# Transformer forward pass with expert feed-forwards, gated convolution and four attentions

A Trainium2 kernel in raw Bass, and a series of changes to it. Each change is traced through the code, then its result is given.

The sync engine streams weights into four `RAW` slots, and the scalar and vector engines split each piece into high and low parts that the tensor engine multiplies into PSUM. Attention works on pairs of heads: the pool stages the queries of each half in `a.qs`, the tensor engine makes scores, the vector engine adds biases and takes the negated maximum, and the scalar engine takes the exponential. In the `na` attention the bias of a pair is loaded into `NB`, and the pool adds a mask to it before the vector engine reads it. Hand-written semaphores order all of this, with counts such as `a.unit0 + it * a.units` for units and `2 * (a.it0 + it)` for staged halves.

## The inputs

The reference program's inputs, by name, type and shape:

~~~text
x: float32 [1, 256, 1024]
meta_tokens: float32 [16, 1024]
emb_ln_g: float32 [1024]
emb_ln_b: float32 [1024]
rel_bias: float32 [32, 8]
w_in: float32 [2, 1024, 3840]
conv_dw: float32 [2, 31, 512]
conv_b: float32 [2, 512]
conv_ln_g: float32 [2, 512]
conv_ln_b: float32 [2, 512]
sinks: float32 [2, 8]
w_attn_proj: float32 [2, 512, 1024]
w_conv_proj: float32 [2, 512, 1024]
w_out: float32 [2, 1024, 1024]
ln1_g: float32 [2, 1024]
ln1_b: float32 [2, 1024]
ffn_w_gate: float32 [1, 1024, 2816]
ffn_w_up: float32 [1, 1024, 2816]
ffn_w_down: float32 [1, 2816, 1024]
router: float32 [1, 1024, 8]
moe_w_gate: float32 [1, 8, 1024, 1408]
moe_w_up: float32 [1, 8, 1024, 1408]
moe_w_down: float32 [1, 8, 1408, 1024]
ln2_g: float32 [2, 1024]
ln2_b: float32 [2, 1024]
c_2: float32 [1, 1024]
ctx_2: float32 [1, 256, 1024]
c_ctx_2: float32 [1024]
w_mod_2: float32 [2, 1024, 9216]
b_mod_2: float32 [2, 9216]
ln_g_2: float32 [2, 3, 1024]
ln_b_2: float32 [2, 3, 1024]
ffn_w_in_2: float32 [2, 2, 1024, 5632]
ffn_w_out_2: float32 [2, 2, 2816, 1024]
na_w_qkv_2: float32 [1, 1024, 3072]
na_w_o_2: float32 [1, 1024, 1024]
na_rpb_2: float32 [1, 16, 15, 31]
wa_w_qkv_2: float32 [1, 1024, 1536]
wa_w_o_2: float32 [1, 1024, 1024]
wa_sinks_2: float32 [1, 16]
~~~

## The kernel

This version passes the check below. Parts that the changes do not touch are left out, as marked.

~~~python
import math
from contextlib import ExitStack, nullcontext
import numpy as np
import concourse.bass as bass
import concourse.mybir as mybir
F32 = mybir.dt.float32
F32R = mybir.dt.float32r
U32 = mybir.dt.uint32
ACT = mybir.ActivationFunctionType
ALU = mybir.AluOpType
AX_X = mybir.AxisListType.X
P = 128
D = 1024
KC = D // P
NMETA, SEQ, CTX = 16, 256, 256
L1 = NMETA + SEQ
T2 = SEQ + CTX
TALL = L1 + CTX
DEPTH = 2
ALPHA = float((2 * DEPTH) ** 0.25)
EPS = 1e-5
HD = 64
SCALE = HD ** -0.5
D_EXP = 1408
KH = D_EXP // P
DOWN_CUT = 6
N_EXP = 8
CONVC = 512
KCV = CONVC // P
TAPS = 31
NBUCK = 32
NEG = -1e30
RAW_SLOTS = 4
PIECES = 2
PIECE_SLOTS = 4
PIECE_W = 1024
AHEAD = 2
BANK_SETS = 4
W_STEP = 2048
MOD_STEPS = 2 * 9 * D // 256
MOD_PER_EXPERT = MOD_STEPS // N_EXP
BW = 400
RPB_R, RPB_C = 15, 31
RPB_LEN = 16 * RPB_R * RPB_C
C_ID, C_PERM, C_COS, C_SIN = 0, 128, 256, 512
C_NAM, C_WAM, C_IOTA, C_END = 768, 832, 1344, 1352
V_EMB = 0
V_LN1 = 16
V_LN2 = V_LN1 + 32
V_B = V_LN2 + 32
V_CLN = V_B + 96
V_CB = V_CLN + 16
V_DW = V_CB + 8
V_BM = V_DW + 2 * KCV * TAPS
V_END = V_BM + 144
def shape_constants():
# ... lines 57 to 72 left out
    c[:, C_NAM:C_NAM + 64] = np.tile(np.where(seen, 0.0, NEG), (2, 1))
# ... lines 74 to 103 left out
    def piece(self, i, s, h):
        return self.p0 + PIECES * s + h + i * self.pieces
    def piece_slot(self, s, h):
        return (PIECES * s + h) % PIECE_SLOTS
    def evacs(self, kind, i, s):
        if kind == "d":
            return self.d0 + self.kinds[:s].count("d") + i * self.kinds.count("d")
        return self.a0 + s - self.kinds[:s].count("d") + i * (self.n - self.kinds.count("d"))
    def loads(self, i, s):
        r = s % RAW_SLOTS
        per = len(range(r, self.n, RAW_SLOTS))
        return self.raw0[r] + s // RAW_SLOTS + 1 + i * per
    def behind(self, r):
        phases = [p for p in (self if self.n_iter > 1 else None, self.prev) if p is not None]
        return min(p.n - 1 - max(x for x in range(p.n) if x % RAW_SLOTS == r) for p in phases)
# ... lines 119 to 124 left out
    def raw_user(self, i, s):
        if s >= RAW_SLOTS:
            return self.piece(i, s - RAW_SLOTS, PIECES - 1) + 1
        return self.piece(i, 0, 0) - PIECES * self.behind(s % RAW_SLOTS)
# ... lines 129 to 143 left out
def plan():
    ph = {}
    prev = None
    full, down = [W_STEP] * KH, [D_EXP] * KC
    def add(name, n_iter, kinds, cols=None):
        nonlocal prev
        prev = ph[name] = Phase(name, prev, n_iter, kinds, cols or [W_STEP] * len(kinds), name == "fb1")
# ... lines 151 to 172 left out
    def __init__(self, sem):
        self.sem, self.n, self.off = sem, 0, 0
    def inc(self, ins, by=1):
        self.n += by
        ins.then_inc(self.sem, by)
        return ins
    @property
    def value(self):
        return self.n + self.off
def build(nc, ins, out, upto=99):
    ph = plan()
    ctx = ExitStack()
    with ctx:
        def sb(name, shape, dt=F32, where=None):
            return (where or ctx).enter_context(nc.sbuf_tensor(name, shape, dt))
        def sem(name):
            return ctx.enter_context(nc.semaphore(name))
        RAW = sb("RAW", [P, RAW_SLOTS, W_STEP])
        WH = [sb(f"WH{h}", [P, PIECE_W], F32R) for h in range(PIECE_SLOTS)]
        WL = [sb(f"WL{h}", [P, PIECE_W], F32R) for h in range(PIECE_SLOTS)]
        H = sb("H", [P, KC, TALL])
        UH = sb("UH", [P, KC, TALL], F32R)
        UL = sb("UL", [P, KC, TALL], F32R)
        TMP = sb("TMP", [P, 4, T2])
        MLD = TMP[0:MOD_STEPS, 0:2, :].rearrange("p a (b n) -> p (a b) n", b=2)
        STD = sb("STD", [P, T2])
        RSTD = sb("RSTD", [P, T2])
        CST = sb("CST", [P, C_END])
        VEC = sb("VEC", [P, V_END])
        MOD = sb("MOD", [P, 2, MOD_STEPS, 2])
        RT = sb("RT", [P, KC, N_EXP])
        CC = sb("CC", [P, KC, 2])
        SCF = sb("SCF", [P, KC, 2])
        ONES = sb("ONES", [P, P])
        ONESC = sb("ONESC", [P, P])
        EPST = sb("EPST", [P, 1])
# ... lines 209 to 212 left out
        NM = sb("NM", [P, 4])
        NMX = sb("NMX", [P, 4])
        DEN = sb("DEN", [P, 4])
        ESK = sb("ESK", [P, 4])
        RDEN = sb("RDEN", [P, 4])
        LG = sb("LG", [P, 2, 8])
        MX8 = sb("MX8", [P, 2, 8])
        IX8 = sb("IX8", [P, 2, 8], U32)
        IXF = sb("IXF", [P, 2, 8])
        OH1 = sb("OH1", [P, 2, 8])
        OH2 = sb("OH2", [P, 2, 8])
        GT = sb("GT", [P, 2, 4])
        with ExitStack() as region:
            HIDH = sb("HIDH", [P, KH, T2], F32R, region)
            HIDL = sb("HIDL", [P, KH, T2], F32R, region)
            SILHT = sb("SILHT", [P, 4, T2], where=region)
            CB = sb("CB", [P, N_EXP, SEQ], where=region)
            SC4 = sb("SC4", [P, KC, 32, 4], F32R, region)
            MROW = sb("MROW", [4, 2, 256], where=region)
        SIL, HT = SILHT[:, 0:2, :], SILHT[:, 2:4, :]
        CBB = SILHT[:, :, :].rearrange("p a b -> p (a b)").rearrange("p (t e c) -> p t e c", t=2, e=N_EXP)
        with ExitStack() as region:
            QKV = sb("QKV", [P, 24, T2], where=region)
            NB = sb("NB", [P, 2, 2, SEQ], where=region)
# ... lines 237 to 240 left out
        with ExitStack() as region:
            SG = sb("SG", [P, 16, L1], where=region)
            HPAD = sb("HPAD", [P, KCV, TAPS - 1 + L1], where=region)
            CONV = sb("CONV", [P, KCV, L1], where=region)
# ... lines 245 to 249 left out
            OHT = sb("OHT", [NBUCK + 1, 2 * BW], where=region)
            BROW = sb("BROW", [8, 2 * BW], where=region)
            RB = sb("RB", [NBUCK + 1, 8], where=region)
# ... lines 253 to 255 left out
            with ExitStack() as sub:
                MIXH = sb("MIXH", [P, KC, L1], F32R, sub)
                MIXL = sb("MIXL", [P, KC, L1], F32R, sub)
        PS = [ctx.enter_context(nc.psum_tensor(f"PS{b}", [P, 512], F32)) for b in range(8)]
        bias_rows = nc.dram_tensor("bias_rows", (8, 2, P, BW), F32, kind="Internal").ap()
        rpb_rows = nc.dram_tensor("rpb_rows", (64, RPB_LEN), F32, kind="Internal").ap()
        mod_rows = nc.dram_tensor("mod_rows", (4, MOD_STEPS, 256), F32, kind="Internal").ap()
        na_bias = nc.dram_tensor("na_bias", (8, 2, 64, 2, 2, SEQ), F32, kind="Internal").ap()
        IDENT = CST[:, C_ID:C_ID + P]
# ... lines 265 to 291 left out
        s_dve = sem("s_dve")
        s_sc = sem("s_sc")
        s_sb = sem("s_sb")
        s_ex = sem("s_ex")
        s_tp = sem("s_tp")
        s_pt = sem("s_pt")
        s_pv = sem("s_pv")
        s_o = sem("s_o")
        s_ot = sem("s_ot")
        s_ath = sem("s_ath")
        s_atl = sem("s_atl")
        s_zero = sem("s_zero")
        s_stq = sem("s_stq")
        s_vt = sem("s_vt")
        s_vs = sem("s_vs")
        s_nbd = [sem(f"s_nbd{h}") for h in range(2)]
        s_nb = sem("s_nb")
        s_rpb = sem("s_rpb")
        s_nas = sem("s_nas")
        s_brow = sem("s_brow")
        s_browd = sem("s_browd")
        s_b1 = sem("s_b1")
        s_cv = sem("s_cv")
        s_mix = sem("s_mix")
        s_mixh = sem("s_mixh")
        s_mixl = sem("s_mixl")
        s_rt = sem("s_rt")
        s_gate = sem("s_gate")
# ... lines 320 to 328 left out
        U_BEFORE = ["win0", "ffn", "win1", "moe", "fa0", "naqkv", "fb0", "fa1", "waqkv", "fb1"]
        U_IDX = {n: k for k, n in enumerate(U_BEFORE)}
        S_BEFORE = ["ffn", "moe", "fa0", "naqkv", "fb0", "fa1", "waqkv", "fb1"]
        S_IDX = {n: k for k, n in enumerate(S_BEFORE)}
        LNS = ["emb", "cv0", "a0", "b0", "cv1", "a1", "b1", "2a0", "2n0", "2b0", "2a1", "2n1", "2b1"]
        LN_IDX = {n: k for k, n in enumerate(LNS)}
# ... lines 335 to 338 left out
        UM_IDX = {n: k for k, n in enumerate(["fa0", "naqkv", "fb0", "fa1", "waqkv", "fb1"])}
# ... lines 340 to 354 left out
        def pairs_of_heads(eng, a, count):
            if a.name == "b0":
                return [nullcontext(i) for i in range(count)]
            return [eng.Fori(0, count)]
# ... lines 359 to 400 left out
        def bounds(p, s, h):
            if p.cols[s] == W_STEP:
                return h * PIECE_W, (h + 1) * PIECE_W
            return (0, DOWN_CUT * P) if h == 0 else (DOWN_CUT * P, D_EXP)
        def multiplied(eng, p, i, s):
            eng.wait_ge(s_pc, p.piece(i, s, PIECES - 1) + 1)
        def unit_of(a, u):
            half, qt = divmod(u, len(a.qts))
            k0, nk = a.keys[qt]
            tiles = [j for j, (c, n) in enumerate(a.vt) if c >= k0 and c + n <= k0 + nk]
            return half, qt, k0, nk, tiles
        def freed(a, it, u, ring):
            base = a.unit0 + it * a.units
            if u >= ring:
                return base + u - ring + 1
            return base - a.units + max(v for v in range(a.units) if v % ring == u) + 1
        def later_unit(a, it, u, more):
            if u < a.units:
                return it, u
            return (it + 1, u - a.units) if more else None
        def reach(eng, sm, value):
            if not (isinstance(value, int) and value <= 0):
                eng.wait_ge(sm, value)
        def vec(col, n=1):
            return VEC[:, col:col + n]
        def mod(layer, idx, c, s):
            t = layer * 72 + idx * KC + c
            return MOD[:, s, t // 2, t % 2:t % 2 + 1]
        STREAM = [(NMETA, SEQ), (L1, CTX)]
        @block.sync
        def _(sp):
            def load(p, i, s, src):
                if not (p.prev is None and s < RAW_SLOTS):
                    sp.wait_ge(s_lo, p.raw_user(i, s))
                sp.dma_start(RAW[:, s % RAW_SLOTS, 0:p.cols[s]], src).then_inc(s_raw[s % RAW_SLOTS], 16)
            def straight(name, w, k0=0):
                p = ph[name]
                for s in range(p.n):
                    load(p, 0, s, w[k0 + s])
            def experts(name, e0, with_mod=False):
                p = ph[name]
                def body(i):
                    s = 0
                    for k in range(KH):
                        load(p, i, s, ins["w_gu"][i + e0, k])
                        s += 1
                        if with_mod and k < MOD_PER_EXPERT:
                            load(p, i, s, ins["w_mod"][i * MOD_PER_EXPERT + k])
                            s += 1
                    for m in range(KC):
                        load(p, i, s, ins["w_dn"][i + e0, m])
                        s += 1
                iterate(sp, p, body)
            def bias_tiles(layer):
                if layer == 0:
                    sp.wait_ge(s_brow, 4)
                    for v in range(2):
                        row = BROW[:, v * BW:(v + 1) * BW].rearrange("h (a w) -> h a w", a=1)
                        sp.dma_start(bias_rows[:, v], row.to_broadcast([8, P, BW])).then_inc(s_browd, 16)
                    sp.wait_ge(s_browd, 32)
                else:
                    sp.wait_ge(s_pc, ph["win1"].p0)
                for q, (q0, nq) in enumerate(((0, NMETA), (NMETA, P), (NMETA + P, P))):
                    nk = q0 + nq
                    pieces = [(0, 0, NMETA)] + ([(1, NMETA, nk - NMETA)] if q else [])
                    for v, k0, n in pieces:
                        src = bass.AP(tensor=bias_rows.tensor, offset=v * P * BW + L1 - q0 + k0,
                                      ap=[[BW - 1, nq], [2 * P * BW, 8], [1, n]])
                        sp.dma_start(B1[q][0:nq, :, k0:k0 + n], src).then_inc(s_b1, 16)
            for i in range(DEPTH):
                if i == 0:
# ... lines 472 to 485 left out
            for i in range(DEPTH):
                experts(f"fa{i}", 2 + N_EXP + 4 * i)
                if i == 0:
                    p = ph["naqkv"]
                    with sp.Fori(0, p.n_iter) as it:
                        for s in range(4):
                            load(p, it, s, ins["w_na"][it * 4 + s])
                else:
                    straight("waqkv", ins["w_wa"])
                straight(f"wo{i}", ins["w_o"][i])
                if i == 0:
                    a = atts["na"]
                    sp.wait_ge(s_nas, 16 * 64)
                    sp.wait_ge(s_pc, ph["naqkv"].p0)
                    with sp.Fori(0, a.inner) as it:
                        for half in range(2):
                            sp.wait_ge(s_sb, a.unit0 + it * a.units - a.units + half * len(a.qts) + 2)
                            sp.dma_start(NB[:, :, half, :], na_bias[it][:, :, :, half, :].rearrange("r q a k -> (r q) a k"))\
                                .then_inc(s_nbd[half], 16)
                experts(f"fb{i}", 2 + N_EXP + 4 * i + 2)
            sp.wait_ge(s_ln, LN_BASE["2b1"] + KC)
            sp.dma_start(out, H[:, :, NMETA:L1]).then_inc(s_out, 16)
            sp.wait_ge(s_out, 16)
        @block.gpsimd
        def _(pool):
            pool.memset(ONES[:, :], 1.0 / D).then_inc(s_ms, 1)
            pool.memset(ONESC[:, :], 1.0 / CONVC).then_inc(s_ms, 1)
            pool.memset(EPST[:, :], EPS).then_inc(s_ms, 1)
            pool.dma_start(rpb_rows, ins["na_rpb"].to_broadcast([64, RPB_LEN])).then_inc(s_rpb, 16)
            pool.wait_ge(s_rpb, 16)
            for qr in range(4):
                for h in range(16):
                    src = bass.AP(tensor=rpb_rows.tensor,
                                  offset=h * RPB_R * RPB_C + (7 - qr) * RPB_C + 15,
                                  ap=[[RPB_LEN - 1, 64], [RPB_C, 4], [1, 64]])
                    dst = na_bias[h // 2, qr % 2, :, qr // 2, h % 2, :].rearrange("q (r k) -> q r k", r=4)
                    pool.dma_start(dst, src).then_inc(s_nas, 16)
            def stage_queries(a, it, half, src, c0, n):
                reach(pool, s_sc, a.unit0 + it * a.units - (0 if half else a.units // 2))
                r = slice(HD * half, HD * half + HD)
                pool.tensor_copy(a.qs[r, half, 0:n], src[r, bass.ds(it, 1), c0:c0 + n]
                                 .rearrange("p a t -> p (a t)")).then_inc(s_stq, 1)
            for i in range(DEPTH):
                if i == 1:
                    pool.wait_ge(s_pc, ph["win1"].p0)
                    pool.wait_ge(s_stq, 2 * atts["b1"].it0)
                pool.memset(HPAD[:, :, 0:TAPS - 1], 0.0).then_inc(s_ms, 1)
                a = atts[f"b{i}"]
                pool.memset(QS1[:, :, :], 0.0).then_inc(s_zero, 1)
                pool.wait_ge(s_eva, ph[f"win{i}"].evacs("a", 0, 3))
                pool.wait_ge(s_zero, i + 1)
                for loop in pairs_of_heads(pool, a, a.inner):
                    with loop as it:
                        for half in range(2):
                            stage_queries(a, it, half, Q1, 0, L1)
            a = atts["na"]
            pool.wait_ge(s_evd, ph["naqkv"].d0)
            pool.wait_ge(s_stq, 2 * a.it0)
            pool.memset(QS2[:, :, :], 0.0).then_inc(s_zero, 1)
            pool.wait_ge(s_eva, ph["naqkv"].evacs("a", 3, 0))
            pool.wait_ge(s_zero, 3)
            with pool.Fori(0, a.inner) as it:
                for half in range(2):
                    pool.wait_ge(s_nbd[half], (it + 1) * 16)
                    pool.wait_ge(s_stq, 2 * (a.it0 + it) + half)
                    mask = CST[:, C_NAM:C_NAM + 64].rearrange("p (a k) -> p a k", a=1).to_broadcast([P, 4, 64])
                    for qt in range(2):
                        nbv = NB[:, qt, half, :].rearrange("p (r k) -> p r k", r=4)
                        last = pool.tensor_tensor(nbv, nbv, mask, ALU.add)
                    last.then_inc(s_nb, 1)
                    pool.wait_ge(s_nb, 2 * it + half + 1)
                    stage_queries(a, it, half, QKV, 0, T2)
            a = atts["wa"]
            pool.wait_ge(s_evd, ph["waqkv"].d0)
            pool.wait_ge(s_stq, 2 * a.it0)
            pool.memset(QS2[:, :, :], 0.0).then_inc(s_zero, 1)
            pool.wait_ge(s_rope, 10)
            pool.wait_ge(s_zero, 4)
            for grp in range(a.groups):
                with pool.Fori(0, a.inner) as i:
                    for half in range(2):
                        stage_queries(a, i + grp * a.inner, half, QKV, 0, SEQ)
        @block.tensor
        def _(pe):
            def piece_product(p, i, s, h, groups, arrives=None):
                pe.wait_ge(s_lo, p.piece(i, s, h) + 1)
                slot = p.piece_slot(s, h)
                order = [(g, x) for g in range(len(groups)) for x in range(len(groups[g][1]))]
                if arrives:
                    order.sort(key=lambda gx: gx[1])
                for g, x in order:
                    ps, terms, opens, closes = groups[g]
                    if arrives and g == 0:
                        pe.wait_ge(arrives[0], arrives[1][x])
                    col, mh, ml = terms[x]
                    wh, wl = WH[slot][:, col:col + P], WL[slot][:, col:col + P]
                    pe.matmul(ps, wh, mh, start=opens and x == 0, stop=False)
                    pe.matmul(ps, wh, ml, start=False, stop=False)
                    last = pe.matmul(ps, wl, mh, start=False, stop=closes and x == len(terms) - 1)
                last.then_inc(s_pc, 1)
            def begin(p, i, s):
                if s >= BANK_SETS or p.n_iter > 1:
                    kind, count = p.bank_user(i, s)
                    pe.wait_ge(s_evd if kind == "d" else s_eva, count)
# ... lines 590 to 614 left out
            def chunks(t, c0, n):
                return lambda k: t[:, k, c0:c0 + n]
            def experts(name, c0, n):
                p = ph[name]
                all_evacuated(p)
                def body(i):
                    s = 0
                    for k in range(KH):
                        pair_step(p, i, s, chunks(UH, c0, n), chunks(UL, c0, n), U_IDX[name] if k == 0 else None)
                        s += 1
                        if p.kinds[s] == "a":
                            mod_step(p, i, s)
                            s += 1
                    for m in range(KC):
                        begin(p, i, s)
                        for h, ks in enumerate((range(DOWN_CUT), range(DOWN_CUT, KH))):
                            terms = [((k - ks[0]) * P, HIDH[:, k, 0:n], HIDL[:, k, 0:n]) for k in ks]
                            made = (s_hidl, [HID_BASE[name] + k + 1 + i * KH for k in ks]) if m == 0 else None
                            piece_product(p, i, s, h, [(PS[2 * (s % BANK_SETS)][:, 0:n], terms, h == 0, h == 1)], made)
                        s += 1
                iterate(pe, p, body)
            def straight(name, c0, n, u=True, ranges=None, xh=UH, xl=UL):
                p = ph[name]
                all_evacuated(p)
                for s in range(p.n):
                    cc, nn = ranges[s] if ranges else (c0, n)
                    pair_step(p, 0, s, chunks(xh, cc, nn), chunks(xl, cc, nn), U_IDX[name] if u and s == 0 else None)
            def norm(name, src, ones, c0, n, waits):
                b0, cs = LN_BASE[name], (KCV if name.startswith("cv") else KC)
                for sm, v in waits:
                    pe.wait_ge(sm, v)
                for c in range(cs):
                    last = pe.matmul(PS[0][:, 0:n], ones[:, :], src[:, c, c0:c0 + n], start=(c == 0), stop=(c == cs - 1))
                last.then_inc(s_mean, 1)
                for c in range(cs):
                    pe.wait_ge(s_sq, b0 + c + 1)
                    last = pe.matmul(PS[1][:, 0:n], ones[:, :], TMP[:, c % 4, 0:n], start=(c == 0), stop=(c == cs - 1))
                    last.then_inc(s_sqf, 1)
            def attention(name):
                a = atts[name]
                def values():
                    for v, src in enumerate(a.vsrc):
                        if v >= 2:
                            pe.wait_ge(s_vs, a.kv0 + v - 1)
                        for j, (c, nt) in enumerate(a.vt):
                            last = pe.transpose(PS[3 + v % 2][0:nt, j * P:(j + 1) * P], src[:, c:c + nt], IDENT)
                        last.then_inc(s_vt, 1)
                def scores(it, u, grp):
                    half, qt, k0, nk, _ = unit_of(a, u)
                    q0, nq = a.qts[qt]
                    if qt == 0:
                        pe.wait_ge(s_stq, 2 * (a.it0 + it) + half + 1)
                    reach(pe, s_ex, freed(a, it, u, 3))
                    pe.matmul(PS[u % 3][0:nq, 0:nk], a.qs[:, half, q0:q0 + nq], a.keysof(it, grp, k0, nk),
                              start=True, stop=True).then_inc(s_sc, 1)
                def turn(it, u):
                    half, qt, k0, nk, tiles = unit_of(a, u)
                    nq = a.qts[qt][1]
                    pe.wait_ge(s_ex, a.unit0 + it * a.units + u + 1)
                    reach(pe, s_pt, freed(a, it, u, 2))
                    for x, j in enumerate(tiles):
                        c, nt = a.vt[j]
                        last = pe.transpose(PS[3 + u % 2][0:nt, x * P:x * P + nq],
                                            a.sbf[0:nq, u % 4, c - k0:c - k0 + nt], IDENT[0:nq, 0:nq])
                    last.then_inc(s_tp, 1)
                def times_values(it, u, grp):
                    half, qt, k0, nk, tiles = unit_of(a, u)
                    nq = a.qts[qt][1]
                    reach(pe, s_o, freed(a, it, u, 2))
                    pe.wait_ge(s_pt, a.unit0 + it * a.units + u + 1)
                    for x, j in enumerate(tiles):
                        nt = a.vt[j][1]
# ... lines 687 to 690 left out
                def pair(i, grp, more):
                    it = i + grp * a.inner
                    for u in range(a.units):
# ... lines 694 to 697 left out
                        times_values(it, u, grp)
                    pe.wait_ge(s_o, a.unit0 + it * a.units + a.units)
                    reach(pe, s_atl, a.it0 + it)
                    for q, (q0, nq) in enumerate(a.qts):
# ... lines 702 to 718 left out
            for i in range(DEPTH):
# ... lines 720 to 725 left out
                all_evacuated(p)
                pe.wait_ge(s_atl, atts[f"b{i}"].it0 + 4)
                pe.wait_ge(s_ul, KC * (U_IDX["win0" if i == 0 else "win1"] + 1))
                pe.wait_ge(s_mixl, (KCV + KC) * i + KCV)
# ... lines 730 to 767 left out
            for i in range(DEPTH):
# ... lines 769 to 779 left out
                else:
# ... lines 781 to 789 left out
                    attention("wa")
                pe.wait_ge(s_atl, atts["na" if i == 0 else "wa"].it0 + 8)
                straight(f"wo{i}", NMETA, nb, False)
                norm(f"2n{i}", H, ONES, NMETA, nb, [(s_evd, ph[f"wo{i}"].evacs("d", 0, 4))])
# ... lines 794 to 796 left out
        def _(act):
            for dst, src in ((CST[:, :], ins["consts"]), (VEC[:, :], ins["vectors"]), (OHT[:, :], ins["onehot"]),
                             (RB[0:NBUCK, :], ins["rel_bias"]), (RB[NBUCK:NBUCK + 1, :], ins["neg_row"]),
                             (RT[:, :, :], ins["router"]), (CC[:, :, :], ins["cond"])):
                act.dma_start(dst, src).then_inc(s_const, 16)
            for l in range(2):
                act.dma_start(SK1[:, l, :], ins["sinks"][l:l + 1, :].to_broadcast([P, 8])).then_inc(s_const, 16)
            act.dma_start(SK2[:, :], ins["sinks_2"].to_broadcast([P, 16])).then_inc(s_const, 16)
            act.dma_start(H[:, :, 0:L1], ins["tokens"]).then_inc(s_x, 16)
            act.dma_start(H[:, :, L1:TALL], ins["ctx"]).then_inc(s_x, 16)
# ... lines 807 to 814 left out
            def ahead(p, i, s, pieces=range(PIECES)):
                later = p.step_ahead(i, s)
                for h in pieces if later else ():
                    high(*later, h)
            def norm(name, src, dst, gcol, c0, n, func=ACT.Identity):
                b0, cs = LN_BASE[name], (KCV if name.startswith("cv") else KC)
                for c in range(cs):
                    act.wait_ge(s_xc, b0 + c + 1)
                    if b0 + c >= 4:
                        act.wait_ge(s_sqf, b0 + c - 3)
                    act.activation(TMP[:, c % 4, 0:n], src[:, c, c0:c0 + n], ACT.Square).then_inc(s_sq, 1)
                act.wait_ge(s_sqf, b0 + cs)
                act.activation(STD[:, 0:n], PS[1][:, 0:n], ACT.Sqrt, bias=EPST[:, 0:1]).then_inc(s_std, 1)
# ... lines 828 to 846 left out
            def experts(name, n):
                p = ph[name]
                def body(i):
                    s = 0
                    for k in range(KH):
                        ahead(p, i, s, (0,))
                        multiplied(act, p, i, s)
                        if k >= 2:
                            act.wait_ge(s_hidl, HID_BASE[name] + k - 1 + i * KH)
                        act.activation(SIL[:, k % 2, 0:n], PS[2 * (s % BANK_SETS)][:, 0:n], ACT.Silu).then_inc(s_sil, 1)
                        if k < KH - 1:
                            ahead(p, i, s, (1,))
                        act.wait_ge(s_evd, p.evacs("d", i, s + 1))
                        act.activation(HIDH[:, k, 0:n], HT[:, k % 2, 0:n], ACT.Copy).then_inc(s_hid, 1)
                        if k == KH - 1:
                            ahead(p, i, s, (1,))
                        s += 1
                        if p.kinds[s] == "a":
                            ahead(p, i, s, (0,))
                            multiplied(act, p, i, s)
                            uses = len(range(k % 2, MOD_PER_EXPERT, 2))
                            if k >= 2:
                                act.wait_ge(s_mr[k % 2], (i * uses + k // 2) * 16)
                            act.activation(MROW[:, k % 2, :], PS[2 * (s % BANK_SETS)][0:4, 0:256], ACT.Copy).then_inc(s_eva, 1)
                            act.wait_ge(s_eva, p.evacs("a", i, s + 1))
                            act.dma_start(mod_rows[:, i * MOD_PER_EXPERT + k, :], MROW[:, k % 2, :]).then_inc(s_mr[k % 2], 16)
                            ahead(p, i, s, (1,))
                            s += 1
                    for m in range(KC):
                        ahead(p, i, s)
                        s += 1
                    if "a" in p.kinds:
                        for b in range(2):
                            act.wait_ge(s_mr[b], (i + 1) * 16 * len(range(b, MOD_PER_EXPERT, 2)))
                iterate(act, p, body)
            def copy_step(p, i, s, dsts, n, scale=1.0):
# ... lines 883 to 887 left out
            def attention(name):
                a = atts[name]
                def exps(it, u):
# ... lines 891 to 893 left out
                    reach(act, s_o, freed(a, it, u, 4))
                    act.wait_ge(s_sb, a.unit0 + it * a.units + u + 1)
                    last = act.activation(a.sbf[0:nq, b, 0:nk], PS[u % 3][0:nq, 0:nk], ACT.Exp, bias=NM[0:nq, b:b + 1],
                                          accum_out=DEN[0:nq, b:b + 1])
# ... lines 898 to 902 left out
                def copy_turned(it, u):
                    half, qt, k0, nk, tiles = unit_of(a, u)
                    nq = a.qts[qt][1]
                    reach(act, s_pv, freed(a, it, u, 2))
                    act.wait_ge(s_tp, a.unit0 + it * a.units + u + 1)
                    if nq == P and all(a.vt[j][1] == P for j in tiles):
                        act.activation(a.pt[:, u % 2, 0:len(tiles) * P], PS[3 + u % 2][:, 0:len(tiles) * P],
# ... lines 910 to 926 left out
                def pair(i, grp, more):
                    it = i + grp * a.inner
                    for u in range(a.units):
                        copy_turned(it, u)
                        later = later_unit(a, it, u + 2, more)
                        if later:
                            exps(*later)
                    act.wait_ge(s_ot, a.it0 + it + 1)
                    act.activation(UH[:, bass.ds(it, 1), a.u0 + a.lo:a.u0 + a.hi].rearrange("p a t -> p (a t)"),
                                   PS[7][:, a.lo:a.hi], ACT.Copy).then_inc(s_ath, 1)
# ... lines 937 to 1039 left out
        def _(dve):
            own = Tally(s_dve)
            def link(ins):
                own.inc(ins)
                dve.wait_ge(s_dve, own.value)
            class looped:
                def __init__(self, i, n_iter, per):
                    self.i, self.n_iter, self.per = i, n_iter, per
                def __enter__(self):
                    self.n0 = own.n
                    own.off = 0 if isinstance(self.i, int) else self.i * self.per
# ... lines 1051 to 1061 left out
            def ahead(p, i, s, pieces=range(PIECES)):
                later = p.step_ahead(i, s)
                for h in pieces if later else ():
                    low(*later, h)
            def norm(name, src, c0, n):
                b0, cs = LN_BASE[name], (KCV if name.startswith("cv") else KC)
                dve.wait_ge(s_mean, LN_IDX[name] + 1)
# ... lines 1069 to 1074 left out
                for c in range(cs):
                    x = src[:, c, c0:c0 + n]
                    dve.tensor_tensor(x, x, RSTD[:, 0:n], ALU.mult).then_inc(s_nrm, 1)
            def make_u(name, c0, n, ln, layer=None, idx=None):
                ub = KC * U_IDX[name]
# ... lines 1080 to 1102 left out
            def experts(name, c0, n, gate=None):
                p = ph[name]
                moe = name == "moe"
                dve.wait_ge(s_hs, S_IDX[name] + 1)
                def body(i):
                    s = 0
                    for k in range(KH):
                        ahead(p, i, s, (0,))
                        multiplied(dve, p, i, s)
                        dve.wait_ge(s_sil, SIL_BASE[name] + k + 1 + i * KH)
                        dve.tensor_tensor(HT[:, k % 2, 0:n], SIL[:, k % 2, 0:n], PS[2 * (s % BANK_SETS) + 1][:, 0:n],
                                          ALU.mult).then_inc(s_evd, 1)
                        if k < KH - 1:
                            ahead(p, i, s, (1,))
                        dve.wait_ge(s_hid, HID_BASE[name] + k + 1 + i * KH)
                        dve.wait_ge(s_evd, p.evacs("d", i, s + 1))
                        dve.tensor_tensor(HIDL[:, k, 0:n], HT[:, k % 2, 0:n], HIDH[:, k, 0:n].bitcast(F32),
                                          ALU.subtract).then_inc(s_hidl, 1)
                        if k == KH - 1:
                            ahead(p, i, s, (1,))
                        s += 1
                        if p.kinds[s] == "a":
                            ahead(p, i, s)
                            s += 1
                    for m in range(KC):
                        ahead(p, i, s, (0,))
                        multiplied(dve, p, i, s)
                        ps = PS[2 * (s % BANK_SETS)]
                        if m == 0:
                            dve.wait_ge(s_evd, p.evacs("d", i, s))
                        if moe:
                            w = CB[:, bass.ds(i, 1), :].rearrange("p a t -> p (a t)")
                            link(dve.tensor_tensor(HT[:, m % 2, 0:n], ps[:, 0:n], w, ALU.mult))
                            x = H[:, m, c0:c0 + n]
                            dve.tensor_tensor(x, x, HT[:, m % 2, 0:n], ALU.add).then_inc(s_evd, 1)
                        elif gate is None:
                            x = H[:, m, c0:c0 + n]
                            dve.tensor_tensor(x, x, ps[:, 0:n], ALU.add).then_inc(s_evd, 1)
                        else:
                            gated(ps, m, n, gate)
                        ahead(p, i, s, (1,))
                        s += 1
                if moe:
                    with dve.Fori(0, p.n_iter) as i, looped(i, p.n_iter, KC):
                        body(i)
                else:
                    iterate(dve, p, body)
# ... lines 1150 to 1156 left out
            def attention(name):
                a = atts[name]
                first = name[0] == "b"
                def has_bias(u):
                    return first or unit_of(a, u)[3] == T2
                def biased(it, u):
                    half, qt, k0, nk, _ = unit_of(a, u)
                    q0, nq = a.qts[qt]
                    b = u % 4
                    reach(dve, s_ex, freed(a, it, u, 4))
                    dve.wait_ge(s_sc, a.unit0 + it * a.units + u + 1)
                    ps = PS[u % 3]
                    if has_bias(u):
                        n = nk if first else SEQ
                        if first:
                            bt = B1[qt + 3 - len(a.qts)]
                            bias = bt[0:nq, bass.ds(2 * it + half, 1), 0:nk].rearrange("p a t -> p (a t)")
                        elif name == "na":
                            bias = NB[:, qt, half, :]
                            if qt == 0:
                                dve.wait_ge(s_nb, 2 * it + half + 1)
                        else:
                            bias = CST[:, C_WAM + SEQ * qt:C_WAM + SEQ * (qt + 1)]
                        link(dve.tensor_tensor(ps[0:nq, 0:n], ps[0:nq, 0:n], bias, ALU.add))
                    if a.sink:
                        link(dve.tensor_reduce(NMX[0:nq, b:b + 1], ps[0:nq, 0:nk], AX_X, ALU.max, negate=True))
                        nsk = NSK1[:, a.layer, bass.ds(2 * it + half, 1)] if first else NSK2[:, bass.ds(2 * it + half, 1)]
                        dve.tensor_tensor(NM[0:nq, b:b + 1], NMX[0:nq, b:b + 1], nsk[0:nq, :], ALU.min).then_inc(s_sb, 1)
                    else:
                        dve.tensor_reduce(NM[0:nq, b:b + 1], ps[0:nq, 0:nk], AX_X, ALU.max,
                                          negate=True).then_inc(s_sb, 1)
                def scaled(it, u):
                    half, qt, k0, nk, _ = unit_of(a, u)
                    nq = a.qts[qt][1]
                    b = u % 4
                    if a.sink:
                        link(dve.tensor_tensor(DEN[0:nq, b:b + 1], DEN[0:nq, b:b + 1], ESK[0:nq, b:b + 1], ALU.add))
                    link(dve.reciprocal(RDEN[0:nq, b:b + 1], DEN[0:nq, b:b + 1]))
                    dve.wait_ge(s_pv, a.unit0 + it * a.units + u + 1)
                    dve.tensor_scalar(a.os[0:nq, qt, HD * half:HD * half + HD], PS[5 + u % 2][0:nq, 0:HD],
                                      RDEN[0:nq, b:b + 1], None, ALU.mult).then_inc(s_o, 1)
                def pair(i, grp, more):
                    it = i + grp * a.inner
                    reach(dve, s_ot, a.it0 + it)
                    for u in range(a.units):
                        later = later_unit(a, it, u + 3, more)
                        if later:
                            biased(*later)
                        dve.wait_ge(s_ex, a.unit0 + it * a.units + u + 1)
                        scaled(it, u)
                    dve.wait_ge(s_ath, a.it0 + it + 1)
                    uu = slice(a.u0 + a.lo, a.u0 + a.hi)
                    dve.tensor_tensor(UL[:, bass.ds(it, 1), uu].rearrange("p a t -> p (a t)"),
                                      PS[7][:, a.lo:a.hi],
                                      UH[:, bass.ds(it, 1), uu].rearrange("p a t -> p (a t)").bitcast(F32),
                                      ALU.subtract).then_inc(s_atl, 1)
                per = sum(has_bias(u) + 1 + 2 * a.sink for u in range(a.units))
                for grp in range(a.groups):
                    for u in range(3):
                        biased(grp * a.inner, u)
                    for loop in pairs_of_heads(dve, a, a.inner - 1):
                        with loop as i, looped(i, a.inner - 1, per):
                            pair(i, grp, True)
                    pair(a.inner - 1, grp, False)
            def conv(layer, c0, n, lo, hi):
                for w in range(lo, hi):
                    for c in range(KCV):
                        x = HPAD[:, c, c0 + w:c0 + w + n]
                        y = CONV[:, c, c0:c0 + n]
                        tap = vec(V_DW + (layer * KCV + c) * TAPS + w)
                        if w == 0:
                            own.inc(dve.tensor_scalar(y, x, tap, vec(V_CB + 4 * layer + c), ALU.mult, ALU.add))
                        elif w < TAPS - 1:
                            dve.wait_ge(s_dve, own.value - KCV + 1)
                            own.inc(dve.scalar_tensor_tensor(y, x, tap, y, ALU.mult, ALU.add))
                        else:
                            dve.wait_ge(s_dve, own.value - KCV + 1 + c)
                            dve.scalar_tensor_tensor(y, x, tap, y, ALU.mult, ALU.add).then_inc(s_cv, 1)
            dve.wait_ge(s_const, 16 * 10)
            own.inc(dve.tensor_scalar(NSK1[:, :, :], SK1[:, :, :], -1.0, None, ALU.mult))
# ... lines 1237 to 1241 left out
            for i in range(DEPTH):
# ... lines 1243 to 1248 left out
                for s in range(3, 7):
# ... lines 1250 to 1252 left out
                    dve.tensor_tensor(HPAD[:, s - 3, TAPS - 1:TAPS - 1 + L1], PS[2 * (s % BANK_SETS)][:, 0:L1],
                                      TMP[:, s % 2, 0:L1], ALU.mult).then_inc(s_evd, 1)
                    ahead(p, 0, s, (1,))
                dve.wait_ge(s_evd, p.evacs("d", 0, 7))
# ... lines 1257 to 1267 left out
                for s in range(4):
                    ahead(p, 0, s, (0,))
                    multiplied(dve, p, 0, s)
                    for m in range(2):
# ... lines 1272 to 1278 left out
                        else:
                            link(second)
                        dve.tensor_tensor(TMP[:, 2 + m, 0:n], TMP[:, 0, 0:n], TMP[:, 1, 0:n], ALU.add).then_inc(s_mix, 1)
                        dve.wait_ge(s_mixh, (KCV + KC) * i + KCV + c + 1)
                        dve.tensor_tensor(MIXL[:, c, c0:c0 + n], TMP[:, 2 + m, 0:n],
# ... lines 1284 to 1345 left out
            for i in range(DEPTH):
# ... lines 1347 to 1359 left out
                else:
# ... lines 1361 to 1363 left out
                    for c in range(10):
# ... lines 1365 to 1367 left out
                        link(dve.tensor_tensor(x, x, CST[:, C_COS:C_COS + SEQ], ALU.mult))
                        dve.tensor_tensor(x, x, TMP[:, c % 2, 0:SEQ], ALU.add).then_inc(s_rope, 1)
                    attention("wa")
                p = ph[f"wo{i}"]
# ... lines 1372 to 1389 left out
def _linear(w, order=None):
    if order is not None:
        w = w[:, order]
    k, m = w.shape
    return np.ascontiguousarray(w.reshape(k // P, P, m // 256, 256).transpose(2, 1, 0, 3).reshape(m // 256, P, -1))
def _gate_up(g, u):
    e = g.shape[0]
    both = np.stack([g, u], 2).reshape(e, KC, P, 2, KH, P)
    return both.transpose(0, 4, 2, 1, 3, 5).reshape(e, KH, P, W_STEP)
def _down(w):
    e = w.shape[0]
    return w.reshape(e, KH, P, KC, P).transpose(0, 3, 2, 1, 4).reshape(e, KC, P, D_EXP)
def _halves(w_in):
    return np.stack([w_in[:, :D_EXP], w_in[:, D_EXP:]])
def _features(v):
    v = np.asarray(v)
    return v.reshape(-1, P).T
# ... lines 1407 to 1461 left out
def kernel(**inputs):
# ... lines 1463 to 1466 left out
    ins = {k: nc.dram_tensor(f"in_{k}", a.shape, F32, kind="ExternalInput").ap() for k, a in arrays.items()}
    out = nc.dram_tensor("out_h", (P, KC, SEQ), F32, kind="ExternalOutput").ap()
# ... lines 1469 to 1473 left out
~~~

## The check

Each version is built for the chip and then run in the instruction-level simulator with its race detector on. The run must end, and the outputs must be finite and agree with the reference within bounds. A version can fail by a data race (a PSUM bank conflict among them), a semaphore race, a deadlock, NaN or inf, wrong values, a read of memory that it has not written, or a refusal by the build. The simulator fills memory that was never written with NaN and refuses most reads of bytes that still belong to an earlier tile.

## Change 1, to the kernel above

~~~diff
--- before.py
+++ after.py
@@ -304,7 +304,7 @@
         s_stq = sem("s_stq")
         s_vt = sem("s_vt")
         s_vs = sem("s_vs")
-        s_nbd = [sem(f"s_nbd{h}") for h in range(2)]
+        s_nbd = sem("s_nbd")
         s_nb = sem("s_nb")
         s_rpb = sem("s_rpb")
         s_nas = sem("s_nas")
@@ -498,10 +498,9 @@
                     sp.wait_ge(s_nas, 16 * 64)
                     sp.wait_ge(s_pc, ph["naqkv"].p0)
                     with sp.Fori(0, a.inner) as it:
-                        for half in range(2):
-                            sp.wait_ge(s_sb, a.unit0 + it * a.units - a.units + half * len(a.qts) + 2)
-                            sp.dma_start(NB[:, :, half, :], na_bias[it][:, :, :, half, :].rearrange("r q a k -> (r q) a k"))\
-                                .then_inc(s_nbd[half], 16)
+                        sp.wait_ge(s_sb, a.unit0 + it * a.units)
+                        sp.dma_start(NB[:, :, :, :], na_bias[it].rearrange("r q a h k -> (r q) a h k"))\
+                            .then_inc(s_nbd, 16)
                 experts(f"fb{i}", 2 + N_EXP + 4 * i + 2)
             sp.wait_ge(s_ln, LN_BASE["2b1"] + KC)
             sp.dma_start(out, H[:, :, NMETA:L1]).then_inc(s_out, 16)
@@ -520,15 +519,15 @@
                                   ap=[[RPB_LEN - 1, 64], [RPB_C, 4], [1, 64]])
                     dst = na_bias[h // 2, qr % 2, :, qr // 2, h % 2, :].rearrange("q (r k) -> q r k", r=4)
                     pool.dma_start(dst, src).then_inc(s_nas, 16)
-            def stage_queries(a, it, half, src, c0, n):
-                reach(pool, s_sc, a.unit0 + it * a.units - (0 if half else a.units // 2))
-                r = slice(HD * half, HD * half + HD)
-                pool.tensor_copy(a.qs[r, half, 0:n], src[r, bass.ds(it, 1), c0:c0 + n]
-                                 .rearrange("p a t -> p (a t)")).then_inc(s_stq, 1)
+            def stage_queries(a, it, src, c0, n):
+                for half in range(2):
+                    reach(pool, s_sc, a.unit0 + it * a.units - (0 if half else a.units // 2))
+                    r = slice(HD * half, HD * half + HD)
+                    pool.tensor_copy(a.qs[r, half, 0:n], src[r, bass.ds(it, 1), c0:c0 + n]
+                                     .rearrange("p a t -> p (a t)")).then_inc(s_stq, 1)
             for i in range(DEPTH):
                 if i == 1:
                     pool.wait_ge(s_pc, ph["win1"].p0)
-                    pool.wait_ge(s_stq, 2 * atts["b1"].it0)
                 pool.memset(HPAD[:, :, 0:TAPS - 1], 0.0).then_inc(s_ms, 1)
                 a = atts[f"b{i}"]
                 pool.memset(QS1[:, :, :], 0.0).then_inc(s_zero, 1)
@@ -536,35 +535,27 @@
                 pool.wait_ge(s_zero, i + 1)
                 for loop in pairs_of_heads(pool, a, a.inner):
                     with loop as it:
-                        for half in range(2):
-                            stage_queries(a, it, half, Q1, 0, L1)
+                        stage_queries(a, it, Q1, 0, L1)
             a = atts["na"]
             pool.wait_ge(s_evd, ph["naqkv"].d0)
-            pool.wait_ge(s_stq, 2 * a.it0)
             pool.memset(QS2[:, :, :], 0.0).then_inc(s_zero, 1)
             pool.wait_ge(s_eva, ph["naqkv"].evacs("a", 3, 0))
             pool.wait_ge(s_zero, 3)
             with pool.Fori(0, a.inner) as it:
-                for half in range(2):
-                    pool.wait_ge(s_nbd[half], (it + 1) * 16)
-                    pool.wait_ge(s_stq, 2 * (a.it0 + it) + half)
-                    mask = CST[:, C_NAM:C_NAM + 64].rearrange("p (a k) -> p a k", a=1).to_broadcast([P, 4, 64])
-                    for qt in range(2):
-                        nbv = NB[:, qt, half, :].rearrange("p (r k) -> p r k", r=4)
-                        last = pool.tensor_tensor(nbv, nbv, mask, ALU.add)
-                    last.then_inc(s_nb, 1)
-                    pool.wait_ge(s_nb, 2 * it + half + 1)
-                    stage_queries(a, it, half, QKV, 0, T2)
+                pool.wait_ge(s_nbd, it * 16 + 16)
+                mask = CST[:, C_NAM:C_NAM + 64].rearrange("p (a k) -> p a k", a=1).to_broadcast([P, 16, 64])
+                nbv = NB[:, :, :, :].rearrange("p a h (r k) -> p (a h r) k", r=4)
+                pool.tensor_tensor(nbv, nbv, mask, ALU.add).then_inc(s_nb, 1)
+                pool.wait_ge(s_nb, it + 1)
+                stage_queries(a, it, QKV, 0, T2)
             a = atts["wa"]
             pool.wait_ge(s_evd, ph["waqkv"].d0)
-            pool.wait_ge(s_stq, 2 * a.it0)
             pool.memset(QS2[:, :, :], 0.0).then_inc(s_zero, 1)
             pool.wait_ge(s_rope, 10)
             pool.wait_ge(s_zero, 4)
             for grp in range(a.groups):
                 with pool.Fori(0, a.inner) as i:
-                    for half in range(2):
-                        stage_queries(a, i + grp * a.inner, half, QKV, 0, SEQ)
+                    stage_queries(a, i + grp * a.inner, QKV, 0, SEQ)
         @block.tensor
         def _(pe):
             def piece_product(p, i, s, h, groups, arrives=None):
@@ -1173,8 +1164,6 @@
                             bias = bt[0:nq, bass.ds(2 * it + half, 1), 0:nk].rearrange("p a t -> p (a t)")
                         elif name == "na":
                             bias = NB[:, qt, half, :]
-                            if qt == 0:
-                                dve.wait_ge(s_nb, 2 * it + half + 1)
                         else:
                             bias = CST[:, C_WAM + SEQ * qt:C_WAM + SEQ * (qt + 1)]
                         link(dve.tensor_tensor(ps[0:nq, 0:n], ps[0:nq, 0:n], bias, ALU.add))
@@ -1201,6 +1190,8 @@
                     for u in range(a.units):
                         later = later_unit(a, it, u + 3, more)
                         if later:
+                            if name == "na" and later[1] == 0:
+                                dve.wait_ge(s_nb, later[0] + 1)
                             biased(*later)
                         dve.wait_ge(s_ex, a.unit0 + it * a.units + u + 1)
                         scaled(it, u)
@@ -1211,6 +1202,8 @@
                                       UH[:, bass.ds(it, 1), uu].rearrange("p a t -> p (a t)").bitcast(F32),
                                       ALU.subtract).then_inc(s_atl, 1)
                 per = sum(has_bias(u) + 1 + 2 * a.sink for u in range(a.units))
+                if name == "na":
+                    dve.wait_ge(s_nb, 1)
                 for grp in range(a.groups):
                     for u in range(3):
                         biased(grp * a.inner, u)
~~~

The change replaces the two per-half `NB` loads and mask adds of a head pair with one load and one add, moves the `s_nb` wait in the vector engine's stream, and drops several `s_stq` waits. Two things are to be checked: whether `s_sb`, `s_nbd` and `s_nb` order each pair's load, mask and reads of `NB`, and whether the pool's instructions around `s_stq` stay ordered without its waits.

`NB` is `[P, 2, 2, SEQ]`, so the single add covers 2 × 2 × 4 = 16 rows of 64. For pair `it` the sync engine waits for `s_sb` at `a.unit0 + it * a.units`, which counts every unit of pair `it - 1`; each read of `NB` is `link`ed ahead of its unit's increment. The load brings `s_nbd` to `it * 16 + 16`, the add brings `s_nb` to `it + 1`, and the vector engine waits for 1 at first and for `later[0] + 1` before unit 0 of each later pair. Load, mask and reads are ordered.

The Trainium skill's GPSIMD page says that consecutive Pool instructions are no barrier between Q7 cores. `pool.wait_ge(s_nb, it + 1)` separates add from staging. The next add follows `s_nbd`, hence `s_sb`, `s_sc`, and the `s_stq` wait in `scores`, so both copies are complete. The memsets stay behind `s_pc` at `ph["win1"].p0` and `s_evd` at the two `d0` counts, which cover work after the preceding attention, whose `scores` waited for its copies.

Verdict: it passes the check.

Result: the version passed the check.

## Change 2, to the kernel above

~~~diff
--- before.py
+++ after.py
@@ -1173,8 +1173,6 @@
                             bias = bt[0:nq, bass.ds(2 * it + half, 1), 0:nk].rearrange("p a t -> p (a t)")
                         elif name == "na":
                             bias = NB[:, qt, half, :]
-                            if qt == 0:
-                                dve.wait_ge(s_nb, 2 * it + half + 1)
                         else:
                             bias = CST[:, C_WAM + SEQ * qt:C_WAM + SEQ * (qt + 1)]
                         link(dve.tensor_tensor(ps[0:nq, 0:n], ps[0:nq, 0:n], bias, ALU.add))
~~~

The change removes the wait on `s_nb` that `biased` makes before it adds `NB[:, qt, half, :]` to the scores. Two things are to be checked: whether the wait on `s_sc` in `biased` implies that the pool's mask add on that half of `NB` has completed, and whether each load into `NB` still follows the last read of the half it replaces.

`biased` still waits for `s_sc` at `a.unit0 + it * a.units + u + 1` before it touches `NB`. The tensor engine's `scores` makes that count, and at `qt == 0` it first waits for `s_stq` at `2 * (a.it0 + it) + half + 1`, the copy of this half. The pool issues that copy behind `pool.wait_ge(s_nb, 2 * it + half + 1)`. The increment sits on the second of the half's two adds, and each Q7 core is strict FIFO by the Trainium skill's TensorE page, so both adds are complete. Units of the same half with a larger `qt` come later in the tensor engine's stream. The score count therefore implies the mask.

The load of a half waits for `s_sb` at `a.unit0 + it * a.units - a.units + half * len(a.qts) + 2`. That counts units `half * len(a.qts)` and the one after it in pair `it - 1`, the two query tiles that `NB` holds for this half. Each bias add is `link`ed, so complete, before its unit increments `s_sb`. The load follows the last read of the half it replaces.

Verdict: it passes the check.

Result: the version passed the check.

## Change 3, on top of change 1

~~~diff
--- before.py
+++ after.py
@@ -528,6 +528,7 @@
             for i in range(DEPTH):
                 if i == 1:
                     pool.wait_ge(s_pc, ph["win1"].p0)
+                    pool.wait_ge(s_stq, 2 * atts["b1"].it0)
                 pool.memset(HPAD[:, :, 0:TAPS - 1], 0.0).then_inc(s_ms, 1)
                 a = atts[f"b{i}"]
                 pool.memset(QS1[:, :, :], 0.0).then_inc(s_zero, 1)
@@ -538,11 +539,13 @@
                         stage_queries(a, it, Q1, 0, L1)
             a = atts["na"]
             pool.wait_ge(s_evd, ph["naqkv"].d0)
+            pool.wait_ge(s_stq, 2 * a.it0)
             pool.memset(QS2[:, :, :], 0.0).then_inc(s_zero, 1)
             pool.wait_ge(s_eva, ph["naqkv"].evacs("a", 3, 0))
             pool.wait_ge(s_zero, 3)
             with pool.Fori(0, a.inner) as it:
                 pool.wait_ge(s_nbd, it * 16 + 16)
+                pool.wait_ge(s_stq, 2 * (a.it0 + it))
                 mask = CST[:, C_NAM:C_NAM + 64].rearrange("p (a k) -> p a k", a=1).to_broadcast([P, 16, 64])
                 nbv = NB[:, :, :, :].rearrange("p a h (r k) -> p (a h r) k", r=4)
                 pool.tensor_tensor(nbv, nbv, mask, ALU.add).then_inc(s_nb, 1)
@@ -550,6 +553,7 @@
                 stage_queries(a, it, QKV, 0, T2)
             a = atts["wa"]
             pool.wait_ge(s_evd, ph["waqkv"].d0)
+            pool.wait_ge(s_stq, 2 * a.it0)
             pool.memset(QS2[:, :, :], 0.0).then_inc(s_zero, 1)
             pool.wait_ge(s_rope, 10)
             pool.wait_ge(s_zero, 4)
~~~

The change adds waits on `s_stq` to the pool's stream, before the later memsets of `QS1` and `QS2` and before each pair's mask add on `NB`. Two things are to be checked: whether each `s_stq` count equals the increments that earlier `stage_queries` calls make, and whether `s_nb` still reaches the count awaited before each pair's first `biased` call.

Each `stage_queries` call runs two halves and adds 1 to `s_stq` in each, so a pair adds 2. The four pairs of `b0` add 8, and `it0` numbers the pairs of earlier attentions, as the wait for `2 * (a.it0 + it) + half + 1` in `scores` uses it. The waits before the memsets ask for `2 * atts["b1"].it0` and `2 * a.it0`, and the one in the `na` loop asks for `2 * (a.it0 + it)`. All of these are copies the pool has already issued, past their own `s_sc` waits, so they complete without a later pool instruction.

`s_nb` rises by 1 per pair, after `s_nbd` reaches `it * 16 + 16`. The sync engine's load for that needs `s_sb` at `a.unit0 + it * a.units`, all units of pair `it - 1`. In `pair` the vector engine calls `biased` three units ahead, so it has issued all those units before `later[1] == 0` makes it wait for `later[0] + 1`. The add of pair `later[0]` brings exactly that count, and pair 0 brings the 1 awaited at the start. No wait depends on an instruction held behind it.

Verdict: it passes the check.

Result: the version passed the check.

## Change 4, on top of change 3

~~~diff
--- before.py
+++ after.py
@@ -1206,8 +1206,6 @@
                                       UH[:, bass.ds(it, 1), uu].rearrange("p a t -> p (a t)").bitcast(F32),
                                       ALU.subtract).then_inc(s_atl, 1)
                 per = sum(has_bias(u) + 1 + 2 * a.sink for u in range(a.units))
-                if name == "na":
-                    dve.wait_ge(s_nb, 1)
                 for grp in range(a.groups):
                     for u in range(3):
                         biased(grp * a.inner, u)
~~~

The change removes the vector engine's wait for `s_nb` to reach 1 before the first `biased` calls of the `na` attention. Two things are to be checked: whether the `s_sc` waits in those calls place them after the first mask add on `NB`, and whether the `s_nb` wait left in `pair` covers the reads of `NB` for every later pair.

The first `biased` call of `na` is unit 0 of pair 0, and it waits for `s_sc` at `a.unit0 + 1` before it reads `NB`. `scores` raises that count after `pe.wait_ge(s_stq, 2 * (a.it0 + it) + half + 1)`, here `2 * a.it0 + 1`. The increment to that value is on the copy of half 0 in pair 0, which the pool issues only after `pool.wait_ge(s_nb, it + 1)` has seen 1. The one `tensor_tensor` behind that 1 masks all 16 rows, both halves. The read therefore follows the first add, and the remaining units of pair 0 stand behind the same wait in the vector engine's stream.

For a later pair, `pair` makes the vector engine wait for `later[0] + 1` when `later[1] == 0`. The values of `later[0]` run from 1 to `a.inner - 1`, and the add of pair `it` brings `s_nb` to `it + 1`. Units 1 and up of that pair are issued after that wait, so every later read of `NB` follows its own mask add.

Verdict: it passes the check.

Result: the version passed the check.

## Change 5, on top of change 1

~~~diff
--- before.py
+++ after.py
@@ -523,8 +523,8 @@
                 for half in range(2):
                     reach(pool, s_sc, a.unit0 + it * a.units - (0 if half else a.units // 2))
                     r = slice(HD * half, HD * half + HD)
-                    pool.tensor_copy(a.qs[r, half, 0:n], src[r, bass.ds(it, 1), c0:c0 + n]
-                                     .rearrange("p a t -> p (a t)")).then_inc(s_stq, 1)
+                    pool.tensor_scalar(a.qs[r, half, 0:n], src[r, bass.ds(it, 1), c0:c0 + n].rearrange("p a t -> p (a t)"),
+                                       SCALE, None, ALU.mult).then_inc(s_stq, 1)
             for i in range(DEPTH):
                 if i == 1:
                     pool.wait_ge(s_pc, ph["win1"].p0)
@@ -543,6 +543,7 @@
             pool.wait_ge(s_zero, 3)
             with pool.Fori(0, a.inner) as it:
                 pool.wait_ge(s_nbd, it * 16 + 16)
+                pool.wait_ge(s_stq, 2 * (a.it0 + it))
                 mask = CST[:, C_NAM:C_NAM + 64].rearrange("p (a k) -> p a k", a=1).to_broadcast([P, 16, 64])
                 nbv = NB[:, :, :, :].rearrange("p a h (r k) -> p (a h r) k", r=4)
                 pool.tensor_tensor(nbv, nbv, mask, ALU.add).then_inc(s_nb, 1)
@@ -550,6 +551,7 @@
                 stage_queries(a, it, QKV, 0, T2)
             a = atts["wa"]
             pool.wait_ge(s_evd, ph["waqkv"].d0)
+            pool.wait_ge(s_stq, 2 * a.it0)
             pool.memset(QS2[:, :, :], 0.0).then_inc(s_zero, 1)
             pool.wait_ge(s_rope, 10)
             pool.wait_ge(s_zero, 4)
~~~

The change makes `stage_queries` multiply by `SCALE` where it copied, and adds two `s_stq` waits, one in the `na` loop and one before the `wa` memset. Two things are to be checked: whether the memsets of `QS1` and `QS2` that gain no wait are ordered after earlier staging, and whether `SCALE` enters the scores exactly once in every attention.

The `QS1` memset of layer 1 stands behind `pool.wait_ge(s_pc, ph["win1"].p0)`. That counts products which the tensor engine makes after `pe.wait_ge(s_atl, atts[f"b{i}"].it0 + 4)` in layer 0, when all four pairs of `b0` are finished. The first `QS2` memset stands behind `s_evd` at `ph["naqkv"].d0`, evacuations that the vector engine makes after `b1`, whose `biased` calls waited for `s_sc`. In both attentions `scores` had waited for `s_stq`, so the earlier copies are complete. Order holds.

`SCALE` is 64 ** -0.5 = 0.125. `scores` multiplies `a.qs` by the keys, `biased` adds the bias and takes the maximum, and `exps` applies `ACT.Exp` with `bias=NM[0:nq, b:b + 1]`. The version it starts from feeds plain copies through these same lines and passes, so the factor the reference asks for is already in the queries or the keys. The diff takes no factor out anywhere. Every query-key product in `b0`, `b1`, `na` and `wa` becomes one eighth of the right one, while biases and sinks keep their size. The softmax weights are finite but wrong.

Verdict: it gives wrong values.

Result: the version gave wrong values.

~~~text
output 0 (1, 256, 1024): relative error 5.321e-02 (under 2e-2 is asked for); farthest at (0, 116, 616): 1.0447648763656616 for 1.5571550130844116
~~~
